# A change to a kernel

A Trainium2 kernel in raw Bass. Each change is traced through the code before it is run; then its result is given, and at the end why.

## The inputs

From the reference program:

~~~python
D_MODEL = 1024
BATCH = 1
SEQ = 256
DEPTH = 2
DEC_BATCH = 8
DEC_SEQ = 8
PAST_LEN = 2048
PAGE_SIZE = 128
N_META = 16
MIX_WIDTH = D_MODEL
POOL_WIDTH = MIX_WIDTH // 2
CONV_WIDTH = MIX_WIDTH - POOL_WIDTH
POOL_WINDOWS = (2, 4, 8, 16)
N_POOL_GROUPS = len(POOL_WINDOWS)
POOL_GROUP = POOL_WIDTH // N_POOL_GROUPS
POOL_BUF = max(POOL_WINDOWS) - 1
CONV_KERNEL = 31
CONV_BUF = CONV_KERNEL - 1
IN_COLS = POOL_WIDTH + 2 * CONV_WIDTH
D_FF = ((8 * D_MODEL // 3 + 255) // 256) * 256
N_EXPERTS = 8
TOP_K = 2
EXPERT_FF = 7 * D_MODEL // 2
N_DENSE = (DEPTH + 1) // 2
N_MOE = DEPTH // 2
RMS_EPS = 1e-6
LN_EPS = 1e-5
kernel_name = 'hybrid_pool_conformer_conv_decoder_step'
_drawn_inputs = setup_inputs
def setup_inputs(seed: int = 0) -> dict:
    key = jax.random.key(seed)
    ks = jax.random.split(key, 24)
    f32 = jnp.float32
    def nrm(k, shape, scale):
        return jax.random.normal(k, shape, f32) * scale
    return {
        'x_prompt': nrm(ks[0], (BATCH, SEQ, D_MODEL), 1.0),
        'x_sample': nrm(ks[1], (DEC_BATCH, DEC_SEQ, D_MODEL), 1.0),
        'state_pool': nrm(ks[2], (DEPTH, DEC_BATCH, POOL_BUF, POOL_WIDTH), 1.0),
        'state_conv': nrm(ks[3], (DEPTH, DEC_BATCH, CONV_BUF, CONV_WIDTH), 0.5),
        'meta_tokens': nrm(ks[4], (N_META, D_MODEL), 1.0),
        'norm1_g': 1.0 + nrm(ks[5], (DEPTH, D_MODEL), 0.02),
        'w_in': nrm(ks[6], (DEPTH, D_MODEL, IN_COLS), D_MODEL ** -0.5),
        'pool_w': nrm(ks[7], (DEPTH, N_POOL_GROUPS, POOL_GROUP, POOL_GROUP), POOL_GROUP ** -0.5),
        'pool_scale': 1.0 + nrm(ks[8], (DEPTH, POOL_WIDTH), 0.02),
        'conv_dw_w': nrm(ks[9], (DEPTH, CONV_KERNEL, CONV_WIDTH), CONV_KERNEL ** -0.5),
        'conv_dw_b': nrm(ks[10], (DEPTH, CONV_WIDTH), 0.02),
        'conv_ln_g': 1.0 + nrm(ks[11], (DEPTH, CONV_WIDTH), 0.02),
        'conv_ln_b': nrm(ks[12], (DEPTH, CONV_WIDTH), 0.02),
        'conv_pw_w': nrm(ks[13], (DEPTH, CONV_WIDTH, CONV_WIDTH), CONV_WIDTH ** -0.5),
        'w_out': nrm(ks[14], (DEPTH, MIX_WIDTH, D_MODEL), MIX_WIDTH ** -0.5),
        'norm2_g': 1.0 + nrm(ks[15], (DEPTH, D_MODEL), 0.02),
        'ffn_w_gate': nrm(ks[16], (N_DENSE, D_MODEL, D_FF), D_MODEL ** -0.5),
        'ffn_w_up': nrm(ks[17], (N_DENSE, D_MODEL, D_FF), D_MODEL ** -0.5),
        'ffn_w_down': nrm(ks[18], (N_DENSE, D_FF, D_MODEL), D_FF ** -0.5),
        'router_w': nrm(ks[19], (N_MOE, D_MODEL, N_EXPERTS), D_MODEL ** -0.5),
        'moe_w_gate': nrm(ks[20], (N_MOE, N_EXPERTS, D_MODEL, EXPERT_FF), D_MODEL ** -0.5),
        'moe_w_up': nrm(ks[21], (N_MOE, N_EXPERTS, D_MODEL, EXPERT_FF), D_MODEL ** -0.5),
        'moe_w_down': nrm(ks[22], (N_MOE, N_EXPERTS, EXPERT_FF, D_MODEL), EXPERT_FF ** -0.5),
        'final_norm_g': 1.0 + nrm(ks[23], (D_MODEL,), 0.02),
    }
def setup_inputs(seed=0):
    import zlib
    import numpy as np
    out = dict(_drawn_inputs(seed))
    spreads = {}
    factors = {}
    for name, (base, spread) in spreads.items():
        noise = np.random.default_rng([zlib.crc32(name.encode()), seed]).standard_normal(out[name].shape)
        drawn = base * np.exp(spread * noise) if base else spread * noise
        out[name] = jnp.asarray(drawn.astype(out[name].dtype))
    for name, factor in factors.items():
        out[name] = (out[name] * factor).astype(out[name].dtype)
    return out
~~~

## The kernel

This version passes the check below. Parts that the changes do not touch are left out, as marked.

~~~python
from contextlib import ExitStack
import concourse.bass as bass
from concourse import mybir
F32 = mybir.dt.float32
F32R = mybir.dt.float32r
I32 = mybir.dt.int32
# ... lines 7 to 12 stand in the diff
RAW = 6
SPLIT = 3
SLOT = 2048
RSQRT_SEED = float(0x5F3759DF)
def hybrid_trunk(nc, x_prompt, x_sample, state_pool, state_conv, meta_tokens, norm1_g, w_in, pool_w,
# ... lines 18 to 20 left out
    D = x_prompt.shape[2]
    SEQ, META = x_prompt.shape[1], meta_tokens.shape[0]
    DB, DS = x_sample.shape[0], x_sample.shape[1]
# ... lines 24 to 29 left out
    NE = router_w.shape[2]
    EF = moe_w_gate.shape[3]
    KD = D // P
    TP = META + SEQ
    T = TP + DB * DS
    TT = T // 3
# ... lines 36 to 40 left out
    PSEG, CSEG = PB + TP, CB + TP
    PS1, CS1 = PB + DS, CB + DS
    PEXT, CEXT = PSEG + DB * PS1, CSEG + DB * CS1
    HB = DB // 2
    WIN_ORDER = [2, 4, 3, 5, 1, 0]
    POOL_ORDER = (2, 3, 0, 1)
# ... lines 47 to 53 left out
    S_POOL_W, S_PW, S_OUT = S_LATE + 1, S_LATE + 2, S_LATE + 3
    MIX_SLOTS = 12 + N_DIAG
    DOWN_PARTS = [[6, 6, 5, 5], [6, 6, 5, 5], [8, 8, 6], [8, 8, 6]]
    FFN_BASE = MIX_SLOTS
    N_GU = 2 * (FF // 256)
    DOWN_BASE = FFN_BASE + N_GU
    MIX_BASE = [0, DOWN_BASE + sum(len(x) for x in DOWN_PARTS)]
    MOE_BASE = MIX_BASE[1] + MIX_SLOTS
# ... lines 62 to 74 stand in the diff
        for name in names:
            GROUP[name] = len(GROUP)
    plan(*[("x", k) for k in range(KD)], ("params",))
    for l in range(L):
# ... lines 79 to 88 left out
        plan(*[("state", l, i) for i in range(5)])
        if l == 0:
# ... lines 91 to 96 stand in the diff
        def sb(name, shape, dt=F32, at=ctx):
            return at.enter_context(nc.sbuf_tensor(name, shape, dt))
        raw = sb("raw", [P, RAW, SLOT])
        w_hi = sb("w_hi", [P, SPLIT, SLOT], F32R)
        w_lo = sb("w_lo", [P, SPLIT, SLOT], F32R)
        h = sb("h", [P, KD, T])
# ... lines 103 to 109 stand in the diff
        params = sb("params", [P, 64 + L * KC * TAPS])
        rw = sb("rw", [P, KD, NE])
        rwg = sb("rwg", [P, KD, NE])
        nt = sb("nt", [P, 3, 4])
# ... lines 114 to 153 left out
        moe = ctx
# ... lines 155 to 200 stand in the diff
        mm_done, evac = sem("mm_done"), sem("evac")
        consts = sem("consts")
        x_landed, par_landed, past_landed = sem("x_landed"), sem("par_landed"), sem("past_landed")
        x_hi_done, x_lo_done = sem("x_hi_done"), sem("x_lo_done")
        sq_ready, sums_done, sums_read = sem("sq_ready"), sem("sums_done"), sem("sums_read")
        ext_zero = sem("ext_zero")
        z_scaled, tanh_done, v_done = sem("z_scaled"), sem("tanh_done"), sem("v_done")
        pooled, pooled_hi, pooled_lo = sem("pooled"), sem("pooled_hi"), sem("pooled_lo")
# ... lines 209 to 212 left out
        diag_hi_done, diag_lo_done, factors_done = sem("diag_hi_done"), sem("diag_lo_done"), sem("factors_done")
        ln_centred, ln_sq = sem("ln_centred"), sem("ln_sq")
        ln_scaled, ln_act, ln_lo = sem("ln_scaled"), sem("ln_act"), sem("ln_lo")
        sq_pair, sq_sum = sem("sq_pair"), sem("sq_sum")
        packed = sem("packed")
        rw_landed, conv_step = sem("rw_landed"), sem("conv_step")
        gate_scaled, silu_done = sem("gate_scaled"), sem("silu_done")
        f_ready, f_hi_done, f_lo_done = sem("f_ready"), sem("f_hi_done"), sem("f_lo_done")
# ... lines 221 to 235 stand in the diff
            return GROUP[[("x", k), ("wout", 0, k), ("down", k)][i]] + 1
# ... lines 237 to 373 left out
        def split_hi_pass(act, p, i):
            n = MOE_BASE + i
            r, hi, _ = parts(n)
# ... lines 377 to 379 left out
        def split_lo_pass(dve, p, i):
            r, hi, lo = parts(MOE_BASE + i)
# ... lines 382 to 385 left out
        def _(sp):
            def reuse(n):
                sp.wait_ge(lo_done, n - RAW + 1)
            for t, r, m, name, row in PIECES:
                sp.dma_start(x_tok[r:r + m, t, :], SRC[name][row:row + m, :]).then_inc(x_landed, 16)
            for n, (src, nk, ncol) in enumerate(SLOTS):
                if is_diag(n):
                    continue
                if n >= RAW:
# ... lines 395 to 400 stand in the diff
                    todo += [(up_slot(j) + i, moe_w_up, i, j) for i in (0, 1)]
                    for jj in ([j - 1] if j else []) + ([j] if j == NJ - 1 else []):
                        todo += [(down_slot(jj) + i, moe_w_down, i, jj) for i in (0, 1)]
                    for i, w, half, jj in todo:
# ... lines 405 to 407 left out
                        if w is moe_w_down:
                            src = we[:, (4 * jj + 2 * half) * P:(4 * jj + 2 * half + 2) * P, :]
                            src = src.rearrange("a (k p) n -> p (a k) n", p=P)
                            dst = raw_slot(n).rearrange("p (k n) -> p k n", k=2)
                        else:
                            src = we[:, 4 * half * P:4 * (half + 1) * P, 512 * jj:512 * (jj + 1)]
# ... lines 414 to 419 stand in the diff
            n_over = sp.value_load(eids[0:1, 6:7], min_val=0, max_val=5)
            with sp.If(n_over > 0):
                with sp.Fori(0, n_over) as i:
# ... lines 423 to 428 stand in the diff
                    sp.wait_ge(fin_out, t + 1)
                    sp.dma_start(DST[name][row:row + m, :], yt[r:r + m, t, :]).then_inc(stored, 16)
                    n_out += 1
            sp.wait_ge(stored, 16 * n_out)
            sp.wait_ge(state_stored, 16 * 5 * L)
        @block.gpsimd
        def _(pool):
            step = [0]
            def link(ins):
                step[0] += 1
                ins.then_inc(pool_step, 1)
                pool.wait_ge(pool_step, step[0])
            link(nc.gpsimd.memset(ident[:], 0.0))
            link(nc.gpsimd.affine_select(out=ident[:], in_=ident[:], compare_op=ALU.not_equal, fill=1.0,
                                         base=0, pattern=[[-1, P]], channel_multiplier=1))
            link(nc.gpsimd.memset(ones[:], 1.0))
# ... lines 445 to 452 stand in the diff
                link(nc.gpsimd.memset(inv_cnt[:, t:t + 1], 1.0 / (t + 1)))
            nc.gpsimd.sem_inc(consts, 1)
# ... lines 455 to 477 left out
            def mixer_layer(l):
# ... lines 479 to 538 left out
                for i, (dst, rows) in enumerate(state_dsts(l)):
                    pool.wait_ge(evac, GROUP[("state", l, i)] + 1)
                    pool.dma_start(dst, state_io[0:rows, i, :]).then_inc(state_stored, 16)
# ... lines 542 to 544 left out
            def fold(x, out):
                n = 2 * NE
                while n > 2:
# ... lines 548 to 553 stand in the diff
            link(nc.gpsimd.tensor_tensor(n_chunks[:], over[:, 0, :], over[:, 1, :], ALU.add))
            link(nc.gpsimd.memset(key[:, 0, 0:1], 0.0))
            for e in range(1, NE):
                link(nc.gpsimd.tensor_tensor(key[:, 0, e:e + 1], key[:, 0, e - 1:e], n_chunks[:, e - 1:e], ALU.add))
            link(nc.gpsimd.tensor_copy(key_sum[:], key[:, 0, NE - 1:NE]))
            link(nc.gpsimd.tensor_scalar(key[:, 1, :], key[:, 0, :], 2.0, None, ALU.add))
            link(nc.gpsimd.tensor_scalar(key[:, 0, :], key[:, 0, :], 1.0, None, ALU.add))
            link(nc.gpsimd.tensor_tensor(key[:], key[:], over[:], ALU.mult))
            flat = key[:].rearrange("p c e -> p (c e)")
            for i in range(6):
# ... lines 564 to 584 stand in the diff
                while at[0] <= min(n, MOE_BASE - 1):
# ... lines 586 to 593 left out
        def split_hi_gu(act, i, s):
            r, hi, _ = parts(FFN_BASE + s)
# ... lines 596 to 598 left out
        def split_lo_gu(dve, i, s):
            r, hi, lo = parts(FFN_BASE + s)
# ... lines 601 to 603 left out
        def _(act):
# ... lines 605 to 712 left out
            for i, (_, rows) in enumerate(state_dsts(1)):
                q = GROUP[("state", 1, i)]
                act.wait_ge(mm_done, q + 1)
                nc.scalar.activation(state_io[0:rows, i, :], ps[0:rows, q % MM_BANKS, :], ACT.Copy).then_inc(evac, 1)
# ... lines 717 to 723 stand in the diff
                act.wait_ge(gather_done, p * 2 + 2)
# ... lines 725 to 737 stand in the diff
                        c = p * NJ + j
                        if i == gate_slot(j) + 1:
# ... lines 740 to 751 stand in the diff
                    if i == 0:
# ... lines 753 to 757 left out
            act.wait_ge(extra_done, 1)
            n_over = act.value_load(eids[0:1, 6:7], min_val=0, max_val=5)
            with act.If(n_over > 0):
                with act.Fori(0, n_over) as i:
# ... lines 762 to 770 stand in the diff
            step = [0]
            def link(ins):
                step[0] += 1
                ins.then_inc(dve_step, 1)
                dve.wait_ge(dve_step, step[0])
# ... lines 776 to 1044 left out
            def over_experts(ap):
                return ap.unsqueeze(2).broadcast_to([TT, 3, NE])
# ... lines 1047 to 1059 left out
            nc.vector.tensor_tensor(gt[:, :, 0], top[:, :, 1], top[:, :, 0], ALU.subtract).then_inc(gap_done, 1)
            for t in range(3):
# ... lines 1062 to 1127 stand in the diff
                dve.wait_ge(t_done, c + 1)
                nc.vector.tensor_tensor(act_f[:], act_s[:], U_, ALU.mult).then_inc(e_f, 1)
            def expert_pass(p):
# ... lines 1131 to 1159 stand in the diff
                    else:
                        after(i - 2)
            with dve.Fori(0, NE) as p:
                expert_pass(p)
            n_over = dve.value_load(eids[0:1, 6:7], min_val=0, max_val=5)
            with dve.If(n_over > 0):
                with dve.Fori(0, n_over) as i:
# ... lines 1167 to 1174 stand in the diff
                nc.vector.scalar_tensor_tensor(yt[:, t, :], yt[:, t, :], nt[0:TT, t, 1:2], gb[:, 1, :], ALU.mult, ALU.mult
                                               ).then_inc(fin_out, 1)
        @block.tensor
        def _(pe):
# ... lines 1179 to 1185 left out
            def mm3(out, a_hi, a_lo, b_hi, b_lo, start, stop):
                nc.tensor.matmul(out, a_hi, b_hi, start=start, stop=False)
                nc.tensor.matmul(out, a_hi, b_lo, start=False, stop=False)
                return nc.tensor.matmul(out, a_lo, b_hi, start=False, stop=stop)
            def dense_slot(n, ncol):
                size = slot_size(n)
                _, hi, lo = parts(n, size)
# ... lines 1193 to 1383 left out
            for c, ks in enumerate(DOWN_PARTS):
                outs = [group(("down", 2 * c + i)) for i in (0, 1)]
                k0 = 0
                for part, nk in enumerate(ks):
                    split_ready(n)
                    hi, lo = dense_slot(n, 256)
                    pe.wait_ge(f_lo_done, min(k0 + nk, NFT))
                    for i in (0, 1):
                        for k in range(nk):
                            cols = slice(P * i, P * (i + 1))
# ... lines 1394 to 1402 left out
            pe.wait_ge(hot_done, 1)
            for t in range(3):
                for u in range(t + 1):
                    nc.tensor.matmul(ps[0:TT, 7, NE * t:NE * (t + 1)], (before if u == t else ones)[0:TT, 0:TT],
                                     hot[:, u, :], start=(u == 0), stop=(u == t))
            for u in range(3):
# ... lines 1409 to 1433 stand in the diff
                        pe.wait_ge(lo_done, p * ES + (MOE_BASE + i + 1))
                        _, hi, lo = (x.rearrange("p (k n) -> p k n", k=4) for x in parts(MOE_BASE + i))
                        for k in range(4):
# ... lines 1437 to 1446 stand in the diff
                        _, hi, lo = (x.rearrange("p (k n) -> p k n", k=2) for x in parts(MOE_BASE + i))
                        for k in range(2):
# ... lines 1449 to 1457 stand in the diff
                    pe.wait_ge(e_silu, c + 1)
                    hidden(j, gate_slot(j), G_, g_done)
                    pe.wait_ge(e_f, c + 1)
# ... lines 1461 to 1486 stand in the diff
                expert_pass(p)
            pe.wait_ge(extra_done, 1)
            n_over = pe.value_load(eids[0:1, 6:7], min_val=0, max_val=5)
            with pe.If(n_over > 0):
# ... lines 1491 to 1497 stand in the diff
def kernel(**inputs):
# ... lines 1499 to 1518 left out
~~~

## The check

Each version is built for the chip and then run in the instruction-level simulator with its race detector on. The run must end, and the outputs must be finite and agree with the reference within bounds. A version can fail by a data race, a semaphore race, a deadlock, NaN or inf, wrong values, a read of memory that it has not written, or a refusal by the build. The simulator fills memory that was never written with NaN and refuses most reads of bytes that still belong to an earlier tile.

## Change 1, to the kernel above

~~~diff
--- before.py
+++ after.py
@@ -7,6 +7,7 @@
 U32 = mybir.dt.uint32
 ALU = mybir.AluOpType
 ACT = mybir.ActivationFunctionType
+AX = mybir.AxisListType
 ds = bass.ds
 P = 128
 MM_BANKS = 6
@@ -62,13 +63,15 @@
     NJ = EF // 512
     ES = 6 * NJ
     assert ES % RAW == 0
-    NSEL = NE + 6
+    CHUNKS = NE + 6
     def gate_slot(j):
         return 0 if j == 0 else 6 * j - 2
     def up_slot(j):
         return gate_slot(j) + 2
     def down_slot(j):
         return 6 * j + 8 if j < NJ - 1 else 6 * j + 4
+    def turn_slot(j):
+        return gate_slot(1) if j == 0 else down_slot(j - 1)
     HALF_DONE = (5, KD - 1)
     GROUP = {}
     def plan(*names):
@@ -91,6 +94,10 @@
             plan(*[("gu", u, i) for u in range(FF // 256) for i in range(4)])
             plan(*[("down", m) for m in range(KD)])
     N_GROUPS = len(GROUP)
+    xg = nc.dram_tensor("xg", (CHUNKS * P, D), F32, kind="Internal").ap()
+    obuf = nc.dram_tensor("obuf", ((CHUNKS + 1) * P, D), F32, kind="Internal").ap()
+    xg_chunks = xg.rearrange("(c p) d -> c p d", p=P)
+    obuf_chunks = obuf.rearrange("(c p) d -> c p d", p=P)
     with ExitStack() as ctx:
         def sem(name):
             return ctx.enter_context(nc.semaphore(name))
@@ -103,7 +110,8 @@
         ident = sb("ident", [P, P])
         ones = sb("ones", [P, P])
         before = sb("before", [P, P])
-        iota_slot = sb("iota_slot", [P, P])
+        earlier_e = sb("earlier_e", [P, NE, NE])
+        extra_base = sb("extra_base", [P, NE])
         iota_e = sb("iota_e", [P, NE])
         inv_cnt = sb("inv_cnt", [P, 16])
         state_io = sb("state_io", [DB * PB, 5, 512])
@@ -155,46 +163,48 @@
         gb = sb("gb", [TT, 2, D], F32, moe)
         yt = sb("yt", [TT, 3, D], F32, moe)
         hn = sb("hn", [TT, 3, D], F32, moe)
-        hn_hi = sb("hn_hi", [TT, 3, D], F32R, moe)
-        hn_lo = sb("hn_lo", [TT, 3, D], F32R, moe)
+        og = sb("og", [TT, 2, 3, D], F32, moe)
         xg_hi = sb("xg_hi", [P, KD, P], F32R, moe)
         xg_lo = sb("xg_lo", [P, KD, P], F32R, moe)
         act_s = sb("act_s", [P, 512], F32, moe)
         act_f = sb("act_f", [P, 512], F32, moe)
-        ft_hi = sb("ft_hi", [P, 4, P], F32R, moe)
-        ft_lo = sb("ft_lo", [P, 4, P], F32R, moe)
-        o_hi = sb("o_hi", [P, D], F32R, moe)
-        o_lo = sb("o_lo", [P, D], F32R, moe)
-        sel = sb("sel", [TT, 3, P], F32R, moe)
-        sel_t = sb("sel_t", [P, T], F32R, moe)
-        slot_gate = sb("slot_gate", [P, 1], F32, moe)
+        ft_hi = sb("ft_hi", [P, 2, 4, P], F32R, moe)
+        ft_lo = sb("ft_lo", [P, 2, 4, P], F32R, moe)
+        o = sb("o", [P, D], F32, moe)
+        xs = sb("xs", [P, D], F32, moe)
         lg = sb("lg", [TT, 3, NE], F32, moe)
         top = sb("top", [TT, 3, 8], F32, moe)
         top_i = sb("top_i", [TT, 3, 8], U32, moe)
         top_f = sb("top_f", [TT, 3, 2], F32, moe)
         gt = sb("gt", [TT, 3, 4], F32, moe)
-        hot1 = sb("hot1", [TT, 3, NE], F32, moe)
-        hot2 = sb("hot2", [TT, 3, NE], F32, moe)
+        hot2 = sb("hot2", [TT, 3, 2, NE], F32, moe)
         hot = sb("hot", [TT, 3, NE], F32, moe)
-        gates = sb("gates", [TT, 3, 2, NE], F32, moe)
-        posm = sb("posm", [TT, 3, NE], F32, moe)
-        posc = sb("posc", [TT, 3, 2, NE], F32, moe)
-        POS = sb("POS", [TT, 3, NSEL], F32, moe)
-        GT = sb("GT", [TT, 3, NSEL], F32, moe)
+        prod = sb("prod", [TT, 3, 2, NE], F32, moe)
+        rank = sb("rank", [TT, 3, 2], F32, moe)
+        jump = sb("jump", [TT, 3, 2], F32, moe)
+        row = sb("row", [TT, 3, 2], F32, moe)
+        row_i = sb("row_i", [TT, 3, 2], I32, moe)
+        lower = sb("lower", [TT, 2, 3], F32, moe)
+        part_gate = sb("part_gate", [TT, 2, 3], F32, moe)
+        out_row = sb("out_row", [TT, 2, 3], F32, moe)
+        out_row_i = sb("out_row_i", [TT, 2, 3], I32, moe)
+        out_gate = sb("out_gate", [TT, 2, 3], F32, moe)
         cnt = sb("cnt", [P, NE], F32, moe)
+        extra = sb("extra", [P, NE], F32, moe)
+        before_e = sb("before_e", [P, NE, NE], F32, moe)
+        key_e = sb("key_e", [P, NE], F32, moe)
         over = sb("over", [P, 2, NE], F32, moe)
         n_chunks = sb("n_chunks", [P, NE], F32, moe)
         key = sb("key", [P, 2, NE], F32, moe)
         pick = sb("pick", [P, 6, 2 * NE], F32, moe)
-        prod = sb("prod", [P, 6, 2 * NE], F32, moe)
+        pick_e = sb("pick_e", [P, 6, 2 * NE], F32, moe)
         key_sum = sb("key_sum", [P, 1], F32, moe)
-        prod3 = sb("prod3", [TT, 3, 2 * NE], F32, moe)
         eids_f = sb("eids_f", [P, 8], F32, moe)
         table_load = sb("table_load", [1, 1], F32, moe)
         eids = sb("eids", [P, 8], I32, moe)
         ps = ctx.enter_context(nc.psum_tensor("ps", [P, 8, 512], F32))
         SUM_BANK, TOKEN_SUMS = ps[:, 6, 0:T], ps[0:TT, 7, 0:3]
-        G_, U_, T_, X0, X1, X2 = (ps[:, i, :] for i in (0, 1, 2, 5, 6, 7))
+        G_, U_, T_, X0, X1 = (ps[:, i, :] for i in (0, 1, 2, 5, 6))
         D_ = ps[:, 3:5, :]
         landed = [sem(f"landed{i}") for i in range(RAW)]
         hi_done, lo_done, w_used = sem("hi_done"), sem("lo_done"), sem("w_used")
@@ -221,15 +231,20 @@
         state_stored = sem("state_stored")
         gb_landed, hn_sq = sem("gb_landed"), sem("hn_sq")
         rwg_done, logits_done, hot_done, ranks_done = sem("rwg_done"), sem("logits_done"), sem("hot_done"), sem("ranks_done")
-        gap_done, exp_done, hn_done, hn_hi_done, hn_lo_done = (sem(n) for n in ("gap_done", "exp_done", "hn_done", "hn_hi_done", "hn_lo_done"))
+        gap_done, exp_done, hn_done, hn_scaled = (sem(n) for n in ("gap_done", "exp_done", "hn_done", "hn_scaled"))
         tok_rstd = sem("tok_rstd")
         routed, extra_done = sem("routed"), sem("extra_done")
         top_done, route_step = sem("top_done"), sem("route_step")
-        sel_ready, gather_done, xg_hi_done, xg_lo_done = (sem(n) for n in ("sel_ready", "gather_done", "xg_hi_done", "xg_lo_done"))
+        xg_filled, rows_done, x_sent, x_first, x_in = (
+            sem(n) for n in ("xg_filled", "rows_done", "x_sent", "x_first", "x_in"))
+        gather_done, xg_hi_done, xg_lo_done = (sem(n) for n in ("gather_done", "xg_hi_done", "xg_lo_done"))
         g_done, u_done, e_silu, e_f, t_done, ft_hi_done, ft_lo_done, d_done = (
             sem(n) for n in ("g_done", "u_done", "e_silu", "e_f", "t_done", "ft_hi_done", "ft_lo_done", "d_done"))
-        o_hi_done, o_lo_done, comb_done, comb_read = (sem(n) for n in ("o_hi_done", "o_lo_done", "comb_done", "comb_read"))
-        selt_done, selt_read = sem("selt_done"), sem("selt_read")
+        o_done, o_stored, o_early = sem("o_done"), sem("o_stored"), sem("o_early")
+        o_last = [sem(f"o_last{i}") for i in (0, 1)]
+        o_last_stored, og_early = sem("o_last_stored"), sem("og_early")
+        og_late = [sem(f"og_late{t}") for t in range(3)]
+        out_rows_done, y_added = sem("out_rows_done"), sem("y_added")
         fin_sq, fin_out, stored = sem("fin_sq"), sem("fin_out"), sem("stored")
         dve_step, act_step, pool_step = sem("dve_step"), sem("act_step"), sem("pool_step")
         def h_group(i, k):
@@ -395,6 +410,9 @@
                     reuse(n)
                 dst = raw[:, n % RAW, 0:nk * ncol].rearrange("p (k n) -> p k n", k=nk)
                 sp.dma_start(dst, src).then_inc(landed[n % RAW], 16)
+                if FFN_BASE + RAW <= n < FFN_BASE + RAW + CHUNKS:
+                    sp.dma_start(xg_chunks[n - FFN_BASE - RAW].rearrange("p (k n) -> p k n", k=KD),
+                                 ones[:].unsqueeze(1).broadcast_to([P, KD, P])).then_inc(xg_filled, 16)
             def load_expert(p, e):
                 for j in range(NJ):
                     todo = [(gate_slot(j) + i, moe_w_gate, i, j) for i in (0, 1)]
@@ -414,6 +432,14 @@
                             src = src.rearrange("a (k p) n -> p (a k) n", p=P)
                             dst = raw_slot(n).rearrange("p (k n) -> p k n", k=4)
                         sp.dma_start(dst, src).then_inc(landed[n % RAW], 16)
+                        if i == gate_slot(2):
+                            sp.wait_ge(gather_done, p * 2 + 2)
+                            sp.dma_start(xs[:], xg_chunks[ds(p + 1, 1)].rearrange("a p d -> p (a d)")
+                                         ).then_inc(x_in, 16)
+                        if i == gate_slot(3):
+                            sp.wait_ge(o_done, p * 2 + 2)
+                            sp.dma_start(obuf_chunks[ds(p, 1)].rearrange("a p d -> p (a d)"), o[:]
+                                         ).then_inc(o_stored, 16)
             with sp.Fori(0, NE) as p:
                 load_expert(p, p)
             sp.wait_ge(extra_done, 1)
@@ -423,6 +449,14 @@
                     e = sp.value_load(eids[0:1, ds(i, 1)], min_val=0, max_val=NE - 1)
                     load_expert(i + NE, e)
                 sp.nop()
+            n_pass = n_over + NE
+            sp.wait_ge(o_stored, n_pass * 16 + 16)
+            sp.sem_inc(o_early, 1)
+            last_chunk = obuf_chunks[ds(n_pass, 1)].rearrange("a p d -> p (a d)")
+            for i in (0, 1):
+                sp.wait_ge(o_last[i], 1)
+                sp.dma_start(last_chunk[:, 512 * i:512 * (i + 1)], o[:, 512 * i:512 * (i + 1)]
+                             ).then_inc(o_last_stored, 16)
             n_out = 0
             for t, r, m, name, row in PIECES:
                 if name != "meta":
@@ -445,8 +479,11 @@
             link(nc.gpsimd.memset(before[:], 0.0))
             link(nc.gpsimd.affine_select(out=before[:], in_=before[:], compare_op=ALU.is_ge, fill=1.0,
                                          base=0, pattern=[[-1, P]], channel_multiplier=1))
-            link(nc.gpsimd.iota(iota_slot[:], pattern=[[1, P]], base=0, channel_multiplier=0,
+            link(nc.gpsimd.iota(extra_base[:], pattern=[[-P, NE]], base=P * (NE - 1), channel_multiplier=0,
                                 allow_small_or_imprecise_dtypes=True))
+            link(nc.gpsimd.memset(earlier_e[:], 1.0))
+            link(nc.gpsimd.affine_select(out=earlier_e[:], in_=earlier_e[:], compare_op=ALU.is_ge, fill=0.0,
+                                         base=-1, pattern=[[1, NE], [-1, NE]], channel_multiplier=0))
             link(nc.gpsimd.iota(iota_e[:], pattern=[[1, NE]], base=0, channel_multiplier=0,
                                 allow_small_or_imprecise_dtypes=True))
             for t in range(16):
@@ -548,6 +585,16 @@
                     n //= 2
                     link(nc.gpsimd.tensor_tensor(x[:, :, 0:n], x[:, :, 0:n], x[:, :, n:2 * n], ALU.add))
                 link(nc.gpsimd.tensor_tensor(out, x[:, :, 0], x[:, :, 1], ALU.add))
+            pool.wait_ge(xg_filled, 16 * CHUNKS)
+            pool.wait_ge(hn_scaled, 3)
+            pool.wait_ge(rows_done, 1)
+            for t in range(3):
+                for k in (0, 1):
+                    nc.gpsimd.indirect_dma_start(
+                        out=xg, out_offset=bass.IndirectOffsetOnAxis(ap=row_i[:, t, k:k + 1], axis=0),
+                        in_=hn[:, t, :], in_offset=None).then_inc(x_sent, 16)
+            pool.wait_ge(x_sent, 16 * 6)
+            pool.dma_start(xs[:], xg_chunks[0]).then_inc(x_first, 16)
             pool.wait_ge(routed, 1)
             for c in (0, 1):
                 link(nc.gpsimd.tensor_scalar(over[:, c, :], cnt[:], float(P * (c + 1)), None, ALU.is_gt))
@@ -564,21 +611,23 @@
                 link(nc.gpsimd.tensor_scalar(pick[:, i, :], flat, float(i + 1), None, ALU.is_equal))
             for i in range(6):
                 for c in (0, 1):
-                    link(nc.gpsimd.tensor_tensor(prod[:, i, NE * c:NE * (c + 1)], pick[:, i, NE * c:NE * (c + 1)],
+                    link(nc.gpsimd.tensor_tensor(pick_e[:, i, NE * c:NE * (c + 1)], pick[:, i, NE * c:NE * (c + 1)],
                                                  iota_e[:], ALU.mult))
-            fold(prod, eids_f[:, 0:6])
+            fold(pick_e, eids_f[:, 0:6])
             link(nc.gpsimd.tensor_tensor(eids_f[:, 6:7], key_sum[:], n_chunks[:, NE - 1:NE], ALU.add))
             link(nc.gpsimd.tensor_copy(eids[:, 0:7], eids_f[:, 0:7]))
-            for c in (0, 1):
-                link(nc.gpsimd.tensor_scalar(posc[:, :, c, :], posm[:], 1.0 - P * (c + 1), None, ALU.add))
-            for i in range(6):
-                for src, dst in ((posc, POS), (gates, GT)):
-                    for t in range(3):
-                        link(nc.gpsimd.tensor_tensor(prod3[:, t, :], src[:, t].rearrange("p c e -> p (c e)"),
-                                                     pick[0:TT, i, :], ALU.mult))
-                    fold(prod3, dst[:, :, NE + i])
-            link(nc.gpsimd.tensor_scalar(POS[:, :, NE:NSEL], POS[:, :, NE:NSEL], -1.0, None, ALU.add))
             pool.sem_inc(extra_done, 1)
+            def gather_outputs(i, t, done):
+                nc.gpsimd.indirect_dma_start(
+                    out=og[:, i, t, :], out_offset=None, in_=obuf,
+                    in_offset=bass.IndirectOffsetOnAxis(ap=out_row_i[:, i, t:t + 1], axis=0)).then_inc(done, 16)
+            pool.wait_ge(out_rows_done, 1)
+            pool.wait_ge(o_early, 1)
+            for t in range(3):
+                gather_outputs(0, t, og_early)
+            pool.wait_ge(o_last_stored, 32)
+            for t in range(3):
+                gather_outputs(1, t, og_late[t])
         def splitter(eng, split):
             at = [0]
             def to(n):
@@ -717,7 +766,7 @@
             act.wait_ge(tok_rstd, 1)
             for t in range(3):
                 act.wait_ge(hn_done, t + 1)
-                nc.scalar.activation(hn_hi[:, t, :], hn[:, t, :], ACT.Copy, scale=nt[0:TT, t, 1:2]).then_inc(hn_hi_done, 1)
+                nc.scalar.activation(hn[:, t, :], hn[:, t, :], ACT.Copy, scale=nt[0:TT, t, 1:2]).then_inc(hn_scaled, 1)
             act.wait_ge(gap_done, 1)
             nc.scalar.activation(gt[:, :, 1], gt[:, :, 0], ACT.Exp).then_inc(exp_done, 1)
             def gathered_hi(p):
@@ -725,13 +774,11 @@
                 for i, x in enumerate((X0, X1)):
                     nc.scalar.activation(xg_hi[:, 4 * i:4 * i + 4, :], x.rearrange("p (k s) -> p k s", k=4), ACT.Copy
                                          ).then_inc(xg_hi_done, 1)
-            def out_hi(p):
+            def out_copy(p):
                 act.wait_ge(d_done, p + 1)
-                act.wait_ge(selt_read, p * 2 + 2)
-                act.wait_ge(comb_read, p * 6 + 1)
+                act.wait_ge(o_stored, p * 16 + 16)
                 for i in (0, 1):
-                    nc.scalar.activation(o_hi[:, 512 * i:512 * (i + 1)], D_[:, i, :], ACT.Copy, scale=slot_gate[:, 0:1]
-                                         ).then_inc(o_hi_done, 1)
+                    nc.scalar.activation(o[:, 512 * i:512 * (i + 1)], D_[:, i, :], ACT.Copy).then_inc(o_done, 1)
             def expert_pass(p):
                 def after(i):
                     for j in range(NJ):
@@ -740,12 +787,12 @@
                             act.wait_ge(g_done, c + 1)
                             act.wait_ge(e_f, c + 1)
                             nc.scalar.activation(act_s[:], G_, ACT.Silu).then_inc(e_silu, 1)
-                        if i == (up_slot(0) + 1 if j == 0 else down_slot(j - 1) + 1):
+                        if i == turn_slot(j):
                             act.wait_ge(t_done, c + 2)
-                            nc.scalar.activation(ft_hi[:], T_.rearrange("p (k s) -> p k s", k=4), ACT.Copy
+                            nc.scalar.activation(ft_hi[:, j % 2], T_.rearrange("p (k s) -> p k s", k=4), ACT.Copy
                                                  ).then_inc(ft_hi_done, 1)
                     if i == 0:
-                        out_hi(p)
+                        out_copy(p)
                 nc.scalar.activation(table_load[:], ones[0:1, 0:1], ACT.Silu)
                 for i in range(ES):
                     split_hi_pass(act, p, i)
@@ -762,9 +809,11 @@
                     expert_pass(i + NE)
                 act.nop()
             n_pass = n_over + NE
-            out_hi(n_pass)
+            act.wait_ge(d_done, n_pass + 1)
+            act.wait_ge(o_early, 1)
+            nc.scalar.activation(o[:, 0:512], D_[:, 0, :], ACT.Copy).then_inc(o_last[0], 1)
             token_squares([(t, i) for t in range(3) for i in (0, 1)],
-                          lambda t, i: act.wait_ge(comb_read, n_pass * 6 + (2 * t + i + 2)), fin_sq)
+                          lambda t, i: act.wait_ge(y_added, 2 * t + i + 4), fin_sq)
         @block.vector
         def _(dve):
             split_to, split_at = splitter(dve, split_lo_dense)
@@ -1062,66 +1111,58 @@
                 nc.vector.max_index(out=top_i[:, t, :], in_max=top[:, t, :], in_values=lg[:, t, :]).then_inc(top_done, 1)
             dve.wait_ge(top_done, 5)
             link(nc.vector.tensor_copy(top_f[:], top_i[:, :, 0:2]))
-            experts = iota_e[0:TT].unsqueeze(1).broadcast_to([TT, 3, NE])
-            link(nc.vector.tensor_tensor(hot1[:], experts, over_experts(top_f[:, :, 0]), ALU.is_equal))
-            link(nc.vector.tensor_tensor(hot2[:], experts, over_experts(top_f[:, :, 1]), ALU.is_equal))
-            nc.vector.tensor_tensor(hot[:], hot1[:], hot2[:], ALU.add).then_inc(hot_done, 1)
+            link(nc.vector.tensor_tensor(hot2[:].rearrange("p t k e -> p (t k) e"),
+                                         iota_e[0:TT].unsqueeze(1).broadcast_to([TT, 6, NE]),
+                                         top_f[:].rearrange("p t k -> p (t k)").unsqueeze(2).broadcast_to([TT, 6, NE]),
+                                         ALU.is_equal))
+            nc.vector.tensor_tensor(hot[:], hot2[:, :, 0, :], hot2[:, :, 1, :], ALU.add).then_inc(hot_done, 1)
             dve.wait_ge(hot_done, 1)
             made(("state", 1, 4))
-            def hn_low(t):
-                dve.wait_ge(hn_hi_done, t + 1)
-                nc.vector.scalar_tensor_tensor(hn_lo[:, t, :], hn[:, t, :], nt[0:TT, t, 1:2], hn_hi[:, t, :].bitcast(F32),
-                                               ALU.mult, ALU.subtract).then_inc(hn_lo_done, 1)
-            hn_low(0)
-            hn_low(1)
+            def pick_expert(out, values):
+                link(nc.vector.tensor_tensor(prod[:], hot2[:], values, ALU.mult))
+                link(nc.vector.tensor_reduce(out[:].rearrange("p t k -> p (t k)"),
+                                             prod[:].rearrange("p t k e -> p (t k) e"), AX.X, ALU.add))
             dve.wait_ge(ranks_done, 1)
-            link(nc.vector.scalar_tensor_tensor(posm[:].rearrange("p t e -> p (t e)"), ps[0:TT, 7, 0:3 * NE], 1.0,
-                                                hot[:].rearrange("p t e -> p (t e)"), ALU.add, ALU.mult))
-            link(nc.vector.tensor_scalar(posm[:], posm[:], -1.0, None, ALU.add))
-            link(nc.vector.tensor_copy(POS[:, :, 0:NE], posm[:]))
-            def select(p):
-                for t in range(3):
-                    nc.vector.tensor_scalar(sel[:, t, :], iota_slot[0:TT, :], POS[:, t, ds(p, 1)], None, ALU.is_equal
-                                            ).then_inc(sel_ready, 1)
-            select(0)
-            hn_low(2)
+            pick_expert(rank, ps[0:TT, 7, 0:3 * NE].rearrange("p (t e) -> p t e", t=3).unsqueeze(2)
+                        .broadcast_to([TT, 3, 2, NE]))
+            link(nc.vector.tensor_copy(cnt[:], ps[:, 7, 3 * NE:4 * NE]))
+            link(nc.vector.tensor_scalar(extra[:], cnt[:], float(P), None, ALU.is_gt))
+            link(nc.vector.scalar_tensor_tensor(extra[:], cnt[:], float(2 * P), extra[:], ALU.is_gt, ALU.add))
+            link(nc.vector.tensor_tensor(before_e[:], extra[:].unsqueeze(1).broadcast_to([P, NE, NE]), earlier_e[:],
+                                         ALU.mult))
+            link(nc.vector.tensor_reduce(key_e[:], before_e[:], AX.X, ALU.add))
+            link(nc.vector.scalar_tensor_tensor(key_e[:], key_e[:], float(P), extra_base[:], ALU.mult, ALU.add))
+            pick_expert(jump, key_e[0:TT].unsqueeze(1).unsqueeze(1).broadcast_to([TT, 3, 2, NE]))
+            link(nc.vector.scalar_tensor_tensor(jump[:], rank[:], P - 0.5, jump[:], ALU.is_gt, ALU.mult))
+            link(nc.vector.scalar_tensor_tensor(row[:], top_f[:], float(P), rank[:], ALU.mult, ALU.add))
+            link(nc.vector.tensor_tensor(row[:], row[:], jump[:], ALU.add))
+            nc.vector.tensor_copy(row_i[:], row[:]).then_inc(rows_done, 1)
             dve.wait_ge(evac, N_GROUPS)
-            nc.vector.memset(sel_t[:].bitcast(F32), 0.0).then_inc(route_step, 1)
-            nc.vector.memset(slot_gate[:], 0.0).then_inc(route_step, 1)
             nc.vector.memset(D_, 0.0).then_inc(route_step, 1)
+            dve.wait_ge(route_step, 1)
+            dve.sem_inc(routed, 1)
+            dve.sem_inc(d_done, 1)
+            dve.sem_inc(o_stored, 16)
+            for s in (e_silu, e_f, t_done, ft_lo_done):
+                dve.sem_inc(s, 1)
             dve.wait_ge(exp_done, 1)
             link(nc.vector.tensor_scalar(gt[:, :, 2], gt[:, :, 1], 1.0, None, ALU.add))
             link(nc.vector.reciprocal(gt[:, :, 2], gt[:, :, 2]))
             link(nc.vector.tensor_tensor(gt[:, :, 3], gt[:, :, 1], gt[:, :, 2], ALU.mult))
-            link(nc.vector.tensor_tensor(gates[:, :, 0, :], hot1[:], over_experts(gt[:, :, 2]), ALU.mult))
-            link(nc.vector.tensor_tensor(gates[:, :, 1, :], hot2[:], over_experts(gt[:, :, 3]), ALU.mult))
-            link(nc.vector.tensor_tensor(gates[:, :, 0, :], gates[:, :, 0, :], gates[:, :, 1, :], ALU.add))
-            nc.vector.tensor_copy(gates[:, :, 1, :], gates[:, :, 0, :]).then_inc(route_step, 1)
-            nc.vector.tensor_copy(GT[:, :, 0:NE], gates[:, :, 0, :]).then_inc(route_step, 1)
-            nc.vector.tensor_copy(cnt[:], ps[:, 7, 3 * NE:4 * NE]).then_inc(route_step, 1)
-            dve.wait_ge(route_step, 6)
-            dve.sem_inc(routed, 1)
-            dve.sem_inc(selt_read, 2)
-            dve.sem_inc(d_done, 1)
-            for s in (e_silu, e_f, t_done, ft_lo_done, comb_read):
-                dve.sem_inc(s, 1)
+            link(nc.vector.tensor_tensor(lower[:, 0, :], row[:, :, 0], row[:, :, 1], ALU.is_lt))
+            link(nc.vector.tensor_tensor(lower[:, 1, :], row[:, :, 0], row[:, :, 1], ALU.is_ge))
+            for i, pick_row in enumerate((ALU.min, ALU.max)):
+                link(nc.vector.tensor_tensor(out_row[:, i, :], row[:, :, 0], row[:, :, 1], pick_row))
+                link(nc.vector.tensor_tensor(out_gate[:, i, :], lower[:, i, :], gt[:, :, 2], ALU.mult))
+                link(nc.vector.tensor_tensor(part_gate[:, i, :], lower[:, 1 - i, :], gt[:, :, 3], ALU.mult))
+            link(nc.vector.tensor_tensor(out_gate[:], out_gate[:], part_gate[:], ALU.add))
+            link(nc.vector.tensor_scalar(out_row[:], out_row[:], float(P), None, ALU.add))
+            nc.vector.tensor_copy(out_row_i[:], out_row[:]).then_inc(out_rows_done, 1)
             def gathered_lo(p):
                 for i, x in enumerate((X0, X1)):
                     dve.wait_ge(xg_hi_done, p * 2 + (i + 1))
                     nc.vector.tensor_tensor(xg_lo[:, 4 * i:4 * i + 4, :], x.rearrange("p (k s) -> p k s", k=4),
                                             xg_hi[:, 4 * i:4 * i + 4, :].bitcast(F32), ALU.subtract).then_inc(xg_lo_done, 1)
-            def out_lo(p):
-                for i in (0, 1):
-                    dve.wait_ge(o_hi_done, p * 2 + (i + 1))
-                    cols = slice(512 * i, 512 * (i + 1))
-                    nc.vector.scalar_tensor_tensor(o_lo[:, cols], D_[:, i, :], slot_gate[:, 0:1],
-                                                   o_hi[:, cols].bitcast(F32), ALU.mult, ALU.subtract).then_inc(o_lo_done, 1)
-            def add_outputs(p, parts_):
-                for i in parts_:
-                    t, half = divmod(i, 2)
-                    dve.wait_ge(comb_done, p * 6 + (i + 1))
-                    cols = yt[:, t, 512 * half:512 * (half + 1)]
-                    nc.vector.tensor_tensor(cols, cols, (X0, X1, X2)[i % 3][0:TT, :], ALU.add).then_inc(comb_read, 1)
             def hidden(c):
                 dve.wait_ge(u_done, c + 1)
                 dve.wait_ge(e_silu, c + 2)
@@ -1131,29 +1172,13 @@
                 def after(i):
                     for j in range(NJ):
                         c = p * NJ + j
-                        if i == up_slot(j) + 1 and j:
+                        if i == up_slot(j) + 1:
                             hidden(c)
-                        if i == (up_slot(0) + 1 if j == 0 else down_slot(j - 1) + 1):
+                        if i == turn_slot(j):
                             dve.wait_ge(ft_hi_done, c + 1)
-                            nc.vector.tensor_tensor(ft_lo[:], T_.rearrange("p (k s) -> p k s", k=4),
-                                                    ft_hi[:].bitcast(F32), ALU.subtract).then_inc(ft_lo_done, 1)
-                    if i == 0:
-                        out_lo(p)
-                    for q in range(3):
-                        if i == up_slot(0) + 1 + q:
-                            add_outputs(p, [q])
-                        if i == down_slot(0) + 1 + q:
-                            add_outputs(p, [3 + q])
-                    if i == gate_slot(4) + 1:
-                        dve.wait_ge(selt_done, p + 1)
-                        nc.vector.tensor_copy(sel_t[:], X0[:, 0:T]).then_inc(selt_read, 1)
-                        nc.vector.tensor_copy(slot_gate[:], X1[:, 0:1]).then_inc(selt_read, 1)
-                    if i == gate_slot(4) + 1:
-                        dve.wait_ge(extra_done, 1)
-                        select(p + 1)
+                            nc.vector.tensor_tensor(ft_lo[:, j % 2], T_.rearrange("p (k s) -> p k s", k=4),
+                                                    ft_hi[:, j % 2].bitcast(F32), ALU.subtract).then_inc(ft_lo_done, 1)
                 for i in range(ES):
-                    if i == up_slot(0) + 3:
-                        hidden(p * NJ)
                     split_lo_pass(dve, p, i)
                     if i == 0:
                         gathered_lo(p)
@@ -1167,8 +1192,19 @@
                     expert_pass(i + NE)
                 dve.nop()
             n_pass = n_over + NE
-            out_lo(n_pass)
-            add_outputs(n_pass, range(6))
+            dve.wait_ge(og_early, 48)
+            for t in range(3):
+                nc.vector.scalar_tensor_tensor(yt[:, t, :], og[:, 0, t, :], out_gate[:, 0, t:t + 1], yt[:, t, :],
+                                               ALU.mult, ALU.add).then_inc(y_added, 1)
+            dve.wait_ge(d_done, n_pass + 1)
+            nc.vector.tensor_copy(o[:, 512:1024], D_[:, 1, :]).then_inc(o_last[1], 1)
+            dve.wait_ge(y_added, 3)
+            for t in range(3):
+                dve.wait_ge(og_late[t], 16)
+                for half in (0, 1):
+                    cols = slice(512 * half, 512 * (half + 1))
+                    nc.vector.scalar_tensor_tensor(yt[:, t, cols], og[:, 1, t, cols], out_gate[:, 1, t:t + 1],
+                                                   yt[:, t, cols], ALU.mult, ALU.add).then_inc(y_added, 1)
             dve.wait_ge(fin_sq, 6)
             rstd_tokens()
             for t in range(3):
@@ -1409,25 +1445,17 @@
                 ins = nc.tensor.matmul(ps[:, 7, 3 * NE:4 * NE], ones[0:TT, :], hot[:, u, :], start=(u == 0), stop=(u == 2))
             ins.then_inc(ranks_done, 1)
             def gather(p, half):
-                pe.wait_ge(sel_ready, p * 3 + 3)
                 for m in range(4 * half, 4 * half + 4):
-                    for t in range(3):
-                        for src in (hn_hi, hn_lo):
-                            ins = nc.tensor.matmul((X0, X1)[half][:, P * (m % 4):P * (m % 4 + 1)],
-                                                   src[:, t, P * m:P * (m + 1)], sel[:, t, :],
-                                                   start=(t == 0 and src is hn_hi), stop=(t == 2 and src is hn_lo))
+                    ins = nc.tensor.transpose((X0, X1)[half][:, P * (m % 4):P * (m % 4 + 1)], xs[:, P * m:P * (m + 1)],
+                                              ident[:])
                 ins.then_inc(gather_done, 1)
-            def combine(p, outputs):
-                pe.wait_ge(o_lo_done, p * 2 + 2)
-                pe.wait_ge(selt_read, p * 2 + 2)
-                for i in outputs:
-                    t, half = divmod(i, 2)
-                    pe.wait_ge(comb_read, p * 6 + max(i - 1, 1))
-                    for o in (o_hi, o_lo):
-                        ins = nc.tensor.matmul((X0, X1, X2)[i % 3][0:TT, :], sel_t[:, TT * t:TT * (t + 1)],
-                                               o[:, 512 * half:512 * (half + 1)], start=(o is o_hi), stop=(o is o_lo))
-                    ins.then_inc(comb_done, 1)
             def expert_pass(p):
+                def turn(j):
+                    pe.wait_ge(e_f, p * NJ + (j + 2))
+                    pe.wait_ge(ft_lo_done, p * NJ + (j + 1))
+                    for k in range(4):
+                        ins = nc.tensor.transpose(T_[:, P * k:P * (k + 1)], act_f[:, P * k:P * (k + 1)], ident[:])
+                    ins.then_inc(t_done, 1)
                 def hidden(j, slot0, out, done):
                     for half in (0, 1):
                         i = slot0 + half
@@ -1437,10 +1465,12 @@
                             kk = 4 * half + k
                             ins = mm3(out, xg_hi[:, kk, :], xg_lo[:, kk, :], hi[:, k, :], lo[:, k, :], kk == 0, kk == 7)
                         ins.then_inc(done if half else w_used, 1)
+                        if i == turn_slot(0):
+                            turn(0)
                 def down(j):
                     pe.wait_ge(ft_lo_done, p * NJ + (j + 2))
                     if j == 0:
-                        pe.wait_ge(o_lo_done, p * 2 + 2)
+                        pe.wait_ge(o_done, p * 2 + 2)
                     for half in (0, 1):
                         i = down_slot(j) + half
                         pe.wait_ge(lo_done, p * ES + (MOE_BASE + i + 1))
@@ -1449,9 +1479,11 @@
                             for d in (0, 1):
                                 cols = slice(512 * d, 512 * (d + 1))
                                 kk = 2 * half + k
-                                ins = mm3(D_[:, d, :], ft_hi[:, kk, :], ft_lo[:, kk, :], hi[:, k, cols], lo[:, k, cols],
+                                ins = mm3(D_[:, d, :], ft_hi[:, j % 2, kk, :], ft_lo[:, j % 2, kk, :], hi[:, k, cols], lo[:, k, cols],
                                           j == 0 and kk == 0, j == NJ - 1 and kk == 3)
                         ins.then_inc(d_done if j == NJ - 1 and half else w_used, 1)
+                        if j < NJ - 1 and half == 0:
+                            turn(j + 1)
                 pe.wait_ge(xg_lo_done, p * 2 + 2)
                 for j in range(NJ):
                     c = p * NJ + j
@@ -1461,26 +1493,11 @@
                     hidden(j, up_slot(j), U_, u_done)
                     if j:
                         down(j - 1)
-                    if j < 2:
-                        combine(p, range(3 * j, 3 * j + 3))
-                    pe.wait_ge(e_f, c + 2)
-                    pe.wait_ge(ft_lo_done, c + 1)
-                    for k in range(4):
-                        ins = nc.tensor.transpose(T_[:, P * k:P * (k + 1)], act_f[:, P * k:P * (k + 1)], ident[:])
-                    ins.then_inc(t_done, 1)
-                    if j == 3:
-                        pe.wait_ge(comb_read, p * 6 + 7)
-                        for t in range(3):
-                            nc.tensor.transpose(X0[:, TT * t:TT * (t + 1)], sel[:, t, :].bitcast(F32), ident[0:TT, 0:TT])
-                        for t in range(3):
-                            ins = nc.tensor.matmul(X1[:, 0:1], sel[:, t, :].bitcast(F32), GT[:, t, ds(p, 1)],
-                                                   start=(t == 0), stop=(t == 2))
-                        ins.then_inc(selt_done, 1)
-                    if j >= NJ - 2:
-                        pe.wait_ge(selt_read, p * 2 + 4)
-                        gather(p + 1, j - (NJ - 2))
+                pe.wait_ge(x_in, p * 16 + 16)
+                gather(p + 1, 0)
+                gather(p + 1, 1)
                 down(NJ - 1)
-            pe.wait_ge(hn_lo_done, 3)
+            pe.wait_ge(x_first, 16)
             gather(0, 0)
             gather(0, 1)
             with pe.Fori(0, NE) as p:
@@ -1491,7 +1508,6 @@
                 with pe.Fori(0, n_over) as i:
                     expert_pass(i + NE)
                 pe.nop()
-            combine(n_over + NE, range(6))
 _INS = ['x_prompt', 'x_sample', 'state_pool', 'state_conv', 'meta_tokens', 'norm1_g', 'w_in', 'pool_w', 'pool_scale',
         'conv_dw_w', 'conv_dw_b', 'conv_ln_g', 'conv_ln_b', 'conv_pw_w', 'w_out', 'norm2_g', 'ffn_w_gate', 'ffn_w_up',
         'ffn_w_down', 'router_w', 'moe_w_gate', 'moe_w_up', 'moe_w_down', 'final_norm_g']
~~~

### Trace

1. Hunks in order.
- Header: `AX` alias, `CHUNKS` = 8+6 = 14, `turn_slot`.
- DRAM: `xg` of 14·128 rows, `obuf` of 15·128 rows.
- SBUF: selection matrices go; `og`, `xs`, `o`, row tables and a two-deep `ft_hi`/`ft_lo` come. X2 (bank 7) goes.
- Semaphores: new sets for scatter, `xs`, `o`, `og`.
- SP: fills `xg` with ones, loads `xs`, stores `o`, sends the last chunk.
- Pool: new constants, scatter, `x_first`, output gathers.
- ACT: `hn` scaled in place, `out_copy`, turn moved.
- DVE: row arithmetic, gates, final adds.
- PE: `gather` by transpose, `turn` moved, `combine` gone.

2. Numbers: T = 16+256+64 = 336, TT = 112, NJ = 7, ES = 42. Slots: gate0 0, up0 2, gate1 4, up1 6, down0 8, gate2 10, …, gate6 34, up6 36, down5 38, down6 40. `turn_slot` gives 4 for j=0, 8 for j=1, 38 for j=6.

3. Are the rows right? `before` is 1 where column exceeds partition, so `rank` counts earlier tokens of the expert. `extra_base` is 128·(7−e). For rank ≥ 128 the row is 128e + rank + 896 − 128e + 128·(earlier extras) = 1024 + 128·earlier + (rank − 128). `earlier_e` keeps 1 where −1+e−e' ≥ 0, so e' < e. `extra` counts cnt>128 plus cnt>256, the same chunks in the order that Pool's `key` numbers. With 672 assignments at most 5 extras exist, so rows end within chunk 12. The integers are exact in fp32, tokens of one expert have different ranks, and a token's two experts differ, so no row repeats within a scatter or between scatters.

4. DVE legality: `pick_expert(rank, ps[0:TT, 7, ...])` has one PSUM input, three free dims, and starts at partition 0. `pick_expert(jump, key_e...)` reads SBUF with steps of 0. The reduce takes [112,6,8] to [112,6]. Each dependent step is inside `link`, so same-engine read-after-write is waited on. `cnt` is also linked, so dropping its `route_step` count leaves `routed` safe: it follows in DVE order.

5. Is `ones` written before SP reads it? The fill stands at slots FFN_BASE+6 to FFN_BASE+19, inside the 22 gate/up slots, so all 14 occur. `reuse(n)` makes SP wait for lower-part splits deep in the program. The PE and split lines that tie those to `consts` are left out; nothing printed contradicts the ordering.

6. The scatter: `pool.wait_ge(xg_filled, 16 * CHUNKS)` waits for all 224, then `hn_scaled` 3 and `rows_done`. ACT scales `hn[:, t, :]` onto itself after `hn_done`, an exact overlap. Six scatters write disjoint rows, and `pool.wait_ge(x_sent, 16 * 6)` takes only the full total. `x_first` reads chunk 0 after that. Padding rows hold ones, so they stay finite.

7. First `gather` writes banks 5 and 6. Was bank 5 still being evacuated? ACT copies the layer 1 state groups before it scales `hn`, and `hn_scaled` leads through `x_sent` and `x_first` to PE. ACT is strict FIFO by the Trainium skill's PSUM page; this carries the old `hn_hi_done` chain's place.

8. `xs` cycle. Pass 0: SP at slot 10 waits `gather_done` 2, loads chunk 1; PE at the pass end waits `x_in` 16 and transposes, making 4. Pass 1 waits 4. The last possible pass, 12, loads chunk 13, inside 14. X0/X1 were read before: PE opened the pass with `pe.wait_ge(xg_lo_done, p * 2 + 2)`. `xg_hi` is overwritten after `gather_done`, which follows every hidden matmul of the pass on PE, where matmuls finish in order.

9. Can the moved turns lock up? With three split buffers, slot n needs slot n−3 used (the exact waits are partly left out). PE finishes slot 4, then `turn(0)` waits `e_f` 2 in pass 0. DVE gives it at loop i=5, from `after(3)`, following split 5, which needs slot 2. `u_done` came with slot 3; `e_silu` comes from ACT's `after(1)`. ACT's ft copy is `after(4)` at i=6 and needs slot 3 used. No cycle.
Middle: slot 8 done, its `w_used` raised, `turn(1)` waits `e_f` 3, from DVE i=9, whose split needs slot 6. Fine.
Last: `turn(6)` after slot 38 needs DVE i=39 (slot 36); ft copies run at i=40 (slot 37), before the loop ends at 41. `down(6)` waits `ft_lo_done` 7p+8, initial 1 plus 7. Agrees.

10. The two-deep ft: does a copy overwrite live data? j=2 writes half 0 after `turn(2)`, issued in `down(1)`, later than all of `down(0)`. j=6 and the next j=0 share half 0, but that turn is after `down(6)`. T_ itself is protected: `turn(j)` waits for ft_lo of j−1. `act_f` is protected by `dve.wait_ge(t_done, c + 1)`.

11. `o` cycle. `o_stored` begins at 16 by `dve.sem_inc`. `out_copy(0)` waits 16 and `d_done` 1, raises `o_done` to 2; SP stores chunk 0 at slot 16 of pass 0, giving 32; `out_copy(1)` waits 32. Each store follows an `o_done` that followed the previous level, so no wait is met by a different increment. `down(0)` of the pass waits `o_done` 2p+2 before restarting D_.

12. Tail. SP waits `n_pass * 16 + 16`, so all `o` stores are done, then raises `o_early`. ACT copies bank 3 and DVE bank 4, separate banks, into separate halves of `o`. SP stores each half to chunk n_pass (8 to 13, below 15).
Early gathers read `obuf` while that store may run. Do they touch the last chunk? Pass q lands in chunk q+1, and `out_row` adds 128. A token's two rows lie in different chunks, so the lower is at most pass n_pass−2, chunk n_pass−1. The bytes are disjoint. A detector that charged an indirect read with all of `obuf` would object; the printed lines do not show that.

13. Gates: `out_gate[0]` takes gt2 when row0 is lower, else gt3; `out_gate[1]` the opposite. Both are linked before use. `og_early` is awaited at 48, its full total; late tiles have their own semaphores. `y_added` reaches 3, then 4 to 9; the ACT wait 2t+i+4 matches 4 to 9.

14. Space: `hn_hi`+`hn_lo` (24 KiB) become `og` (24 KiB); `o_hi`/`o_lo` become `o`/`xs`; ft adds 4 KiB; `sel`, `sel_t`, `iota_slot` and the small tables give nearly all of it back. Growth is under 1 KiB and the total cannot be formed. The new name `row` is a loop variable in SP's own function only, as printed.

15. Weighing: no fault closed against the change. The riskiest access is the early read of `obuf` beside the last store, closed by `ALU.min` choosing the lower row with `o_early` after every earlier store. What remains is conservative tracking of indirect DMAs and a small space growth. A pass is expected.

Verdict before the run: it passes the check (chance of passing: 77 in 100).

### Result

The version failed with a data race.

~~~text
RaceCondition: Single-core race (core 0)
READ(eids) without proper synchronization with prior op WRITE(eids) which is Pool instruction #230, but this READ is only synchronized with Pool instructions through #179.
Prior Instruction I-1359 :  PL TensorCopy wait:S[pool_step]>=180 out=[dt.int32@eids_set:[[8, 128], [1, 7]]] in=[dt.float32@eids_f_set:[[8, 128], [1, 7]]]  update:S[pool_step]++1
Current Instruction I-4577 : DVE TensorLoad out=[R[DVE_tmp_load_eids_4576]] in=[dt.int32@eids_set+6:[[8, 1], [1, 1]]] 
~~~

## Trying a fix

The message sets Pool's `TensorCopy` into `eids` (instruction #230, I-1359), which is `tensor_copy(eids[:, 0:7], eids_f[:, 0:7])`, against DVE's `TensorLoad` I-4577 at `eids_set+6`, the `value_load` of `n_over`. DVE is ordered only behind Pool's instructions through #179. Pool signals `extra_done` after that copy. The old DVE pass took `dve.wait_ge(extra_done, 1)` before `select(p + 1)`; the change removed both, and with them DVE's only printed wait on that count. Waits of SP, ACT and PE do not order DVE's load unless a later signal of theirs reaches it. A repair has to order the load after the copy. One wait directly before `dve.value_load` does so, outside the loop. SP, ACT and PE already have it before their loads, so no other printed load needs mending.

~~~diff
--- before.py
+++ after.py
@@ -1187,4 +1187,5 @@
             with dve.Fori(0, NE) as p:
                 expert_pass(p)
+            dve.wait_ge(extra_done, 1)
             n_over = dve.value_load(eids[0:1, 6:7], min_val=0, max_val=5)
             with dve.If(n_over > 0):
~~~

The wait puts DVE's load behind Pool's increment, which follows the linked copy. `extra_done` is raised once and never reset, so no count shifts. Pool needs only `routed` and earlier signals to reach it, all given before DVE's passes, so no cycle arises. No space is added. The remaining risk lies after the load: the extra passes, and early indirect reads of `obuf` beside the last store, which a conservative detector might refuse. Chance of passing: 82 in 100.

The patched version passed the check.

The passing run confirms that the missing wait was the fault and that the early `obuf` reads raise no objection; the patched version was not run on a chip. The wait cures the race and, standing after the eight passes, gives up none of the change. One phrase of the forecast is too strong, "all given before DVE's passes": no printed DVE line waits for SP's `xg_filled`, though that signal needs no pass.

## Why change 1 failed

The rule is from the message and from the Trainium skill's architecture page: engines synchronize only through semaphores. Before the change, the wait above `select(p + 1)` inside the loop also protected the load after it.

On a chip nothing enforces the order either. Eight expert passes probably outlast Pool's short chain, so harm is unclear and not run; a stale count would give DVE a different trip count from the other engines.

The trace in hindsight. No step visited the tail load on DVE. Step 1's DVE line lists "row arithmetic, gates, final adds" and omits the removed block `if i == gate_slot(4) + 1:` with its wait. Steps 8 to 13 follow other semaphores, new and old; `extra_done` is never traced to its readers.

The printed code showed the gap: in the failing version `dve.value_load` stands directly after `expert_pass(p)`, unlike the loads on the other three engines. `og_early` does come from Pool after the copy, but DVE awaits it only after the load.

Step 15's "no fault closed against the change" therefore falls. Its riskiest access, the early `obuf` read, was not what the checker reported, and the patched version passed with it in place. Recounted, the row formula in step 3, the slots in step 2 and the levels in steps 8, 9 and 11 hold.

To carry over. When a change deletes a block containing a semaphore wait, list every later access by that engine, read or write, which relied on the wait, including register loads after the loop, and compare with the other engines that load the same value.
